# A change to a kernel

A Trainium2 kernel in raw Bass. Each change is traced through the code before it is run; then its result is given, and at the end why.

## The inputs

From the reference program:

~~~python
D_MODEL = 1024
BATCH = 1
SEQ = 512
DEPTH = 2
HEAD_DIM = 64
A_HEADS = 8
B_HEADS = 4
DILATED_CONFIGS = ((128, 1), (512, 4), (2048, 16))
MAX_WINDOW = 2048
Q_BLOCK = 128
A_WIDTH = A_HEADS * HEAD_DIM
B_QK_WIDTH = B_HEADS * 2 * HEAD_DIM
B_V_WIDTH = B_HEADS * 2 * HEAD_DIM
ATTN_IN = 3 * A_WIDTH + 2 * B_QK_WIDTH + B_V_WIDTH
ATTN_OUT = A_WIDTH + B_V_WIDTH
ATTN_SPLITS = (A_WIDTH, 2 * A_WIDTH, 3 * A_WIDTH, 3 * A_WIDTH + B_QK_WIDTH, 3 * A_WIDTH + 2 * B_QK_WIDTH)
LRU_WIDTH = D_MODEL
LRU_BLOCKS = 8
LRU_BLOCK_WIDTH = LRU_WIDTH // LRU_BLOCKS
LRU_C = 8.0
REC_CONV = 4
FFN_DIM = 3 * D_MODEL
FFN_CONV = 3
N_EVEN = (DEPTH + 1) // 2
N_ODD = DEPTH // 2
NORM_EPS = 1e-6
NEG_INF = -1e30
CHUNK = 64
A_HEADS_2 = 4
A_W = A_HEADS_2 * HEAD_DIM
A_LEFT_CHUNKS = 8
A_MAX_REL = 128
B_Q_LORA = 256
B_KV_LORA = 128
B_NOPE = 64
B_ROPE = 32
B_V = 64
ROPE_THETA = 10000.0
C_HEADS = 4
C_W = C_HEADS * HEAD_DIM
FORGET_BIAS_MEAN = 3.0
CONV_CH = 256
CONV_K = 31
N_BRANCH = 4
def setup_inputs(seed=0):
    out = dict(first_inputs(seed))
    for name, value in second_inputs(seed + 1).items():
        if name != "x":
            out[name + "_2"] = value
    return out
def setup_inputs(seed=0):
    import zlib
    import numpy as np
    out = dict(_drawn_inputs(seed))
    spreads = {}
    factors = {'a_q_norm': 8.0,
     'a_k_norm': 8.0,
     'b_q_norm': 3.624,
     'b_k_norm': 3.981,
     'b_sub_norm': 3.399,
     'b_lam_q1': 8.0,
     'rec_norm': 4.439,
     'rec_gate_a_b': 8.0,
     'rec_gate_x_b': 8.0,
     'ffn_conv_b': 4.51,
     'b_gate_2': 8.0,
     'rel_bias_2': 5.346,
     'g_q_lat_2': 8.0,
     'g_kv_lat_2': 8.0,
     'b_dw_2': 4.952,
     'g_conv_ln_2': 9.099,
     'b_conv_ln_2': 26.928,
     'b_forget_2': 34.472,
     'g_ffn_2': 2.755}
    for name, (base, spread) in spreads.items():
        noise = np.random.default_rng([zlib.crc32(name.encode()), seed]).standard_normal(out[name].shape)
        drawn = base * np.exp(spread * noise) if base else spread * noise
        out[name] = __import__('jax').numpy.asarray(drawn.astype(out[name].dtype))
    for name, factor in factors.items():
        out[name] = (out[name] * factor).astype(out[name].dtype)
    return out
~~~

## The kernel

This version passes the check below. Parts that the changes do not touch are left out, as marked.

~~~python
import math
from contextlib import ExitStack
import numpy as np
import concourse.bass as bass
from concourse import mybir
F32 = mybir.dt.float32
F32R = mybir.dt.float32r
I32 = mybir.dt.int32
ALU = mybir.AluOpType
ACT = mybir.ActivationFunctionType
P = 128
S = 512
NB = 4
# ... lines 14 to 24 left out
    def tick(self, *events, by=1):
        self.n += by
        for event in events:
            self.at[event] = self.n
        return self.sem, by
class Blank:
    def then_inc(self, sem, by):
        pass
    def wait_ge(self, sem, value):
        pass
# ... lines 35 to 41 left out
    def wait_ge(self, signal, event=None):
        value = signal.n if event is None else signal.at[event] if self.counted else signal.at.get(event, 0)
        if self.seen.get(signal, 0) < value:
            self.seen[signal] = value
            self.on.wait_ge(signal.sem, value)
# ... lines 47 to 62 left out
def fixed_tables():
# ... lines 64 to 71 left out
    rope = np.zeros((P, 4), np.float32)
    j = np.arange(16, dtype=np.float32)
    inv = (np.float32(1.0) / (np.float32(10000.0) ** (j / np.float32(16)))).astype(np.float32)
    rope[64:128, 0] = np.tile(inv, 4)
# ... lines 76 to 88 left out
def program(nc, x_in, small_in, fixed_in, heads_in, rel_in, pos_in, out):
    lay, nsmall = small_layout()
    ctx = ExitStack()
    with ctx:
# ... lines 93 to 99 left out
        scratch = nc.dram_tensor("forget", [4, S], F32).ap()
        fgt = sb("fgt", [P, 6, 16])
        tiny = sb("tiny", [P, 256])
        hT = sb("hT", [P, 8, S])
# ... lines 104 to 114 left out
        tmp = sb("tmp", [P, 10, S])
# ... lines 116 to 122 left out
        banks = [ctx.enter_context(nc.psum_tensor(f"ps{i}", [P, S], F32)) for i in range(8)]
# ... lines 124 to 128 left out
        one1024, one256, one128, one1 = (ones[:, i, :] for i in range(4))
        eps = tiny[:, 0:1]
# ... lines 131 to 150 left out
        mean = signal("mean")
        score, turned, mixed = signal("score"), signal("turned"), signal("mixed")
        w_high = signal("w_high")
        high = signal("high")
        squared, rooted = signal("squared"), signal("rooted")
# ... lines 156 to 166 left out
        vec = signal("vec")
# ... lines 168 to 173 left out
        xr = [hi_lo(xs, k) for k in range(8)]
# ... lines 175 to 188 left out
        def mat(name, layer, c0, kn=8, segs=None, lead=()):
            return [(name, (layer,) + lead, P * k, segs or [(c0, c0 + P)]) for k in range(kn)]
# ... lines 191 to 193 left out
        for c in range(8):
            y["first", c] = (hid[:, 8 * (c // 4) + c % 4, :], hid[:, 8 * (c // 4) + 4 + c % 4, :])
        for layer in range(2):
            for c, pair in enumerate([(hid[:, 0, :], hid[:, 2, :]), (hid[:, 1, :], hid[:, 3, :]), hi_lo(hid, 12),
# ... lines 198 to 200 left out
        def attention_steps(stage, units, beside, behind=None):
            n_blocks = NB * units
            steps, later = [], []
            late = None
            for n in range(n_blocks + LAG):
                due, later = later[:1], later[1:]
                if n < n_blocks:
# ... lines 208 to 215 stand in the diff
                        steps.append(("mix", late))
                        later += ends_of(stage, late)
                        late = None
                    steps.append(("unturn", n - LAG))
                    if (n - LAG) % NB == NB - 1:
                        late = (n - LAG) // NB
                steps += (behind or {}).get(n, [])
            if late is not None:
                steps.append(("mix", late))
                later += ends_of(stage, late)
            for i, stage_ in enumerate(later):
                steps += beside.get(n_blocks + LAG + i, [])
# ... lines 228 to 241 stand in the diff
            return [("vb", (half, i, j)) for i in range(2) for j in range(2)]
        def behind_next(p, after):
# ... lines 244 to 250 stand in the diff
        parts0 += [[f] for f in unit_steps(6)] + behind_next(6, unit_steps(7))
        beside0 = {}
        for i, part in enumerate(parts0):
            beside0.setdefault(0 if i < 2 else i - 1 if i < 6 else i - 2, []).extend(part)
# ... lines 255 to 264 stand in the diff
        def qk_ready(n):
            return pairs.index((n // 4, n % 4 // 2)), n % 2
# ... lines 267 to 290 stand in the diff
            return [2 * u % 4, (2 * u + 1) % 4] if u < 4 else [u % 4]
        def blocks_of(u):
            return range(NB * u, NB * u + NB)
        tslots = [btab[:, 0, :], btab[:, 1, :], tmp[:, 8, :], tmp[:, 9, :]]
        def rel_table(k):
            return tmp[:, 1 + k, :]
        rec_banks = (0, 1, 2, 3, 6, 7, 4, 5)
# ... lines 298 to 304 left out
        def tensor(T):
            pe = T.on
            free = [None] * 8
            ring = {"banks": [5, 6, 7], "i": -1}
            def next_bank(key):
                ring["i"] = (ring["i"] + 1) % len(ring["banks"])
                bank_of[key] = ring["banks"][ring["i"]]
                return bank_of[key]
# ... lines 313 to 319 stand in the diff
                    if key not in place:
                        put(key, P, specs[k], (group, k0))
                    slab, at = place[key]
                    wh = w_hi[:, slab % NPAIR, at:at + P]
                    wl = w_lo[:, slab % NPAIR, at:at + P]
                    rh, rl = rhs[k]
                    T.wait_ge(w_low, slab)
                    operand(k)
                    if k == 0:
                        wait_bank(bank)
                    pe.matmul(banks[bank][:], wh, rh, start=(k == 0), stop=False)
                    pe.matmul(banks[bank][:], wh, rl, start=False, stop=False)
                    last = pe.matmul(banks[bank][:], wl, rh, start=False, stop=(k == len(specs) - 1))
# ... lines 333 to 338 stand in the diff
                t.then_inc(*mean.tick(event))
            def x_chunk(m):
                return lambda k: T.wait_ge(low, ("x", m, k))
            def root(m):
                T.wait_ge(summed, (m, 7))
                T.wait_ge(ready, "ones")
                wait_bank(7)
                sum_over(7, ("root", m), one1024, [tmp[:, 0, :]])
                free[7] = (rooted, ("root", m))
            def root_by_token(m):
                T.wait_ge(inverse, ("root", m))
                wait_bank(7)
                for b in range(NB):
                    t = pe.matmul(banks[7][:, b:b + 1], rt[0:1, P * b:P * b + P], ones[0:1, 3, 0:1], start=True, stop=True)
                t.then_inc(*mean.tick(("by_token", m)))
# ... lines 354 to 377 left out
            def scores(stage, n, lanes):
                i = n % NB
                w = P * (i + 1)
                for part in range(len(lanes[0])):
                    for k, mats in enumerate(lanes):
                        q, kk = mats[part]
                        first, last = part == 0, part == len(mats) - 1
# ... lines 385 to 390 left out
            def turn(stage, n):
                i, lam_ = n % NB, is_lam(stage, n // NB)
                for k in range(1 if lam_ else 2):
                    bk = turn_bank(stage, n, k)
                    T.wait_ge(weight, (stage, n, k))
                    T.wait_ge(l_common, "common")
                    wait_bank(bk)
# ... lines 398 to 448 left out
            def qk_turn(p):
# ... lines 450 to 465 left out
            pe.matmul(banks[7][:, 0:2], one1, lp, start=True, stop=True).then_inc(*mean.tick("lam"))
# ... lines 467 to 470 left out
            t.then_inc(*mean.tick("tokens"))
# ... lines 472 to 477 left out
            def y_first(k):
                T.wait_ge(low, ("y", "first", k))
            def out_first(o, k0, k1):
                linear(out_banks[o], ("attn_out", o), mat("attn_w_out", 0, P * o), [y["first", c] for c in range(8)],
                       y_first, k0, k1)
            for what, a in steps0:
# ... lines 484 to 492 left out
                elif what == "score":
                    u = a // NB
                    q, k_ = (u, 4 + u) if u < 4 else (4 + u, 8 + u)
                    if a % NB == 0:
# ... lines 497 to 499 left out
                    scores("first", a, [[(att[64 * h:64 * h + 64, q, :], att[64 * h:64 * h + 64, k_, :])] for h in range(2)])
                elif what == "turn":
                    turn("first", a)
                elif what == "mix":
                    if a < 4:
                        mix("first", a, lambda j, k: att[:, 16 + j, 128 * a + 64 * k:128 * a + 64 * k + 64],
                            lambda j: T.wait_ge(moved if j % 2 else vec, ("va", j)))
                    else:
# ... lines 508 to 531 stand in the diff
                        linear(bank, ("down", L, part, o), mat("ffn_w_down", L, P * o, 24)[12 * part:12 * part + 12],
                               [hi_lo(hid, k) for k in range(12)],
                               lambda k: T.wait_ge(low, ("hid", L, 12 * part + k)))
                        free[bank] = (resid, ("down", L, part, o))
            network(0, 1)
            def rec_0(c):
                bg, bx = 2 * (c % 2), 2 * (c % 2) + 1
                linear(bg, ("rec_g", c), mat("rec_w_in", 0, P * c), xr, x_chunk(2))
                free[bg] = (act, ("rec_g", c))
                if c == 0:
                    root(2)
                linear(bx, ("rec_x", c), mat("rec_w_in", 0, 1024 + P * c), xr, x_chunk(2))
                free[bx] = (taps, ("rec", c))
            def rec_1(c):
                pair = hi_lo(hid, 8 + c % 2)
                for bank, name, gate in ((4, "rec_a", "rec_gate_a_w"), (5, "rec_i", "rec_gate_x_w")):
                    linear(bank, (name, c), [(gate, (0, c), 0, [(0, P)])], [pair], lambda k: T.wait_ge(low, ("rec_x", c)))
                    free[bank] = (act, (name, c))
            def rec_out(o, k0, k1):
                linear(rec_banks[o], ("rec_out", o), mat("rec_w_out", 0, P * o),
                       [(hid[:, c, :], hid[:, 8 + c, :]) for c in range(8)],
                       lambda k: T.wait_ge(pool, ("rec_y", k)), k0, k1)
# ... lines 554 to 564 left out
            def hybrid(L):
                m = 4 + 2 * L
                va_segs = [(512, 768), (1696, 1952)]
                def plain(key, c0=0, segs=None):
                    bk = next_bank(key)
                    linear(bk, key, mat("w_in_2", L, c0, segs=segs), xr, x_chunk(m))
                    return bk
                def c_head(n, c0):
                    bk = plain(("c_head", L, n), c0)
                    free[bk] = (scaled, ("c_head", L, n))
                def gated(n, c):
# ... lines 576 to 589 left out
                for what, a in steps2:
                    if what == "latent":
                        bk = plain(("latent", L, a), (768, 896, 1024)[a])
                        free[bk] = (scaled, ("latent", L, a))
                    elif what == "latent_norms":
                        for which, (lhs, parts) in enumerate(((one256, (0, 1)), (one128, (2,)))):
                            bk = next_bank(("latent_norm", L, which))
                            for n in parts:
                                T.wait_ge(squared, ("latent", L, n))
                            wait_bank(bk)
                            sum_over(bk, ("latent", L, which), lhs, [att[:, 11 + n, :] for n in parts])
                            free[bk] = (rooted, ("latent", L, which))
                    elif what == "rope":
                        bk = plain(("rope", L), segs=[(1952, 1956), 60, (1152, 1184), (1168, 1184), (1152, 1168)])
                        free[bk] = (vec, ("rope", L))
                    elif what == "b_key":
                        bk = next_bank(("b_key", L, a))
# ... lines 607 to 609 left out
                    elif what == "b_query":
                        q0 = 96 * a
                        bk = next_bank(("b_query", L, a))
# ... lines 613 to 616 left out
                    elif what == "b_values":
# ... lines 618 to 624 left out
                        for half in range(2):
                            bk = next_bank(("b_values", L, half))
                            wait_bank(bk)
# ... lines 628 to 638 left out
                    elif what == "d_input":
                        c, half = a
                        bk = plain(("d", L, c, half), (1956, 2212)[half] + P * c)
# ... lines 642 to 648 left out
                    elif what == "conv_var":
                        for c in range(2):
                            T.wait_ge(squared, ("conv", L, c))
# ... lines 652 to 658 left out
                    elif what == "score":
                        u, c = a // NB, a // NB % 2
                        lanes = []
                        for k in range(2):
                            o = 64 * k
                            if u < 2:
                                if a % NB == 0:
                                    T.wait_ge(scaled, ("c_head", L, c))
                                    T.wait_ge(scaled, ("c_head", L, 2 + c))
                                lanes.append([(att[o:o + 64, c, :], att[o:o + 64, 2 + c, :])])
                            elif u < 4:
                                h = 2 * c + k
                                if a % NB == 0:
                                    T.wait_ge(moved, ("b_query", L, h))
                                    T.wait_ge(vec, ("b_query", L, h))
                                    T.wait_ge(moved if h % 2 else vec, ("b_key", L, h))
                                    T.wait_ge(moved if h else vec, ("rope_key", L, h))
                                lanes.append([(att[0:96, 8 + h, :], att[0:96, 12 + h, :])])
                            else:
                                p0 = 64 * k + 32 * c
                                if a % NB == 0:
                                    T.wait_ge(scaled, ("c_head", L, 4 + c))
                                    T.wait_ge(scaled, ("c_head", L, 6 + c))
# ... lines 682 to 687 left out
                    elif what == "mix":
                        u, c = a, a % 2
                        if u in (2, 3):
                            mix(L, u, lambda j, k: att[:, 20 + j // 2, 256 * (j % 2) + 128 * c + 64 * k:
                                                       256 * (j % 2) + 128 * c + 64 * k + 64],
                                lambda j: T.wait_ge(moved if j // 2 else vec, ("b_values", L, j // 2)))
# ... lines 694 to 704 left out
                for part in range(2):
# ... lines 706 to 711 left out
                    for o in range(8):
                        bank = (0, 1, 2, 3)[o % 4]
                        linear(bank, ("down2", L, part, o), mat("w_down_2", L, P * o, 32)[16 * part:16 * part + 16],
                               [hi_lo(hid, k) for k in range(16)],
                               lambda k: T.wait_ge(low, ("hid2", L, 16 * part + k)))
# ... lines 717 to 720 left out
        def scalar(A):
            ac = A.on
            high_done = {"n": 0}
            def slab_high(n):
# ... lines 725 to 727 left out
                ac.activation(w_hi[:, n % NPAIR, :], raw[:, n % NRAW, :], ACT.Copy).then_inc(*w_high.tick(n))
# ... lines 729 to 733 left out
            def unit_weights(group, i):
                while high_done["n"] < opens[group, 0][i] + NPAIR:
                    slab_high(high_done["n"])
                    high_done["n"] += 1
            def square_chunk(m, c):
                gname, g0 = gains[m]
                if m == 0:
                    A.wait_ge(l_x[c // 2], "x")
                    A.wait_ge(l_small, "small")
                else:
                    A.wait_ge(resid, ("chunk", m, c))
                if gname:
                    ac.activation(xr[c][0], hT[:, c, :], ACT.Identity, scale=col(gname, g0 + c)).then_inc(
# ... lines 747 to 753 stand in the diff
                else:
                    if c > 2:
                        A.wait_ge(summed, (m, c - 2))
                    ac.activation(tmp[:, 1 + c % 2, :], hT[:, c, :], ACT.Square).then_inc(*squared.tick(("x", m, c)))
            def root(m):
                A.wait_ge(mean, ("root", m))
                A.wait_ge(ready, "ones")
                if m > 1:
                    A.wait_ge(inverse, ("root", m - 1))
                ac.activation(tmp[:, 3, :], banks[7][:], ACT.Sqrt, bias=eps, scale=1.0).then_inc(*rooted.tick(("root", m)))
            def copy(dst, src, event, scale=1.0):
                ac.activation(dst, src, ACT.Copy, scale=scale).then_inc(*moved.tick(event))
            def take_high(dst, src, event):
                ac.activation(dst, src, ACT.Copy).then_inc(*high.tick(event))
# ... lines 768 to 783 left out
            ac.dma_start(small[:], small_in).then_inc(*l_small.tick("small", by=16))
            for q in range(4):
                ac.dma_start(hT[:, 2 * q:2 * q + 2, :], x_in[:, 2 * q:2 * q + 2, :]).then_inc(*l_x[q].tick("x", by=16))
            ac.dma_start(common[:], fixed_in).then_inc(*l_common.tick("common", by=16))
            ac.dma_start(rp[64:128, :].bitcast(I32), pos_in.broadcast_to([64, S])).then_inc(*l_pos.tick("pos", by=16))
# ... lines 789 to 793 left out
            def qk(p, i, j):
# ... lines 795 to 801 left out
                ac.activation(tmp[:, 4 + i, :], banks[pair_banks[p][i]][:], ACT.Square).then_inc(*squared.tick(("qk", p, i)))
            def qk_root(p):
                A.wait_ge(vec, ("qk_mean", p))
                ac.activation(head_sum[p % 2], head_sum[p % 2], ACT.Sqrt).then_inc(*rooted.tick(("qk", p)))
            def qk_turn(p):
# ... lines 807 to 811 left out
            def values_out(group, event, bank0, dst):
                for b in (1, 3):
                    A.wait_ge(product, (group, "block", b))
                    copy(dst(b), banks[bank0 + b][:], event + (b,), scale=rtok[:, b:b + 1])
            weights("va")
            A.wait_ge(mean, "lam")
            ac.activation(le, banks[7][:, 0:2], ACT.Exp).then_inc(*act.tick("lam"))
            A.wait_ge(mean, "tokens")
            A.wait_ge(ready, "ones")
            ac.activation(rtok, banks[4][:, 0:NB], ACT.Sqrt, bias=eps, scale=1.0).then_inc(*rooted.tick("tokens"))
# ... lines 822 to 830 left out
            for what, a in steps0:
# ... lines 832 to 845 left out
                elif what == "score":
                    rise("first", a)
                elif what == "unturn":
                    unturn("first", a, [0])
                elif what == "mix":
                    A.wait_ge(mixed, ("first", a))
                    if a < 4:
                        take_high(y["first", a][0], banks[4][:], ("y", "first", a))
                    else:
                        if a > 4:
                            A.wait_ge(mean, ("sub", a - 1))
                        ac.activation(tmp[:, 1, :], banks[4][:], ACT.Square).then_inc(*squared.tick(("sub", a)))
                elif what == "submean":
                    A.wait_ge(mean, ("sub", a))
                    if a > 4:
                        A.wait_ge(low, ("y", "first", a - 1))
                    ac.activation(tmp[:, 2, :], banks[7][:], ACT.Sqrt, bias=eps,
                                  scale=1.0).then_inc(*rooted.tick(("sub", a)))
                elif what == "subnorm":
                    A.wait_ge(vec, ("subnorm", a))
                    take_high(y["first", a][0], tmp[:, 2, :], ("y", "first", a))
                elif what == "out":
                    weights(("attn_out", a[0]), a[1])
            for o in range(8):
                weights(("attn_out", o), 7 if o < 6 else 0)
                if o:
# ... lines 872 to 874 left out
            ac.activation(s2, s2, ACT.Exp, scale=-1.0).then_inc(*act.tick("softplus"))
            def network(L, m):
                bc = lay["ffn_conv_b"][0] + 48 * L
                wc = lay["ffn_conv_w"][0] + 144 * L
                for part in range(2):
                    for c in range(12 * part, 12 * part + 12):
                        for half in range(2):
# ... lines 882 to 885 left out
                            A.wait_ge(scaled, ("up", L, c, half))
                            if c >= 3:
                                A.wait_ge(low, ("hid", L, c - 3))
                            ac.activation(tmp[:, 4 + j % 6, :], banks[j % 6][:], ACT.Identity,
                                          bias=small[:, bc + ch:bc + ch + 1],
# ... lines 891 to 893 left out
                        A.wait_ge(taps, ("up", L, c, 0))
                        ac.activation(g, g, ACT.Gelu_apprx_tanh).then_inc(*act.tick(("gelu", L, c)))
# ... lines 896 to 906 left out
            def rec_0(c):
# ... lines 908 to 913 left out
                ac.activation(att[:, c, :], banks[bg][:], ACT.Gelu_apprx_tanh).then_inc(*act.tick(("rec_g", c)))
# ... lines 915 to 921 left out
            def rec_1(c):
# ... lines 923 to 928 left out
                ac.activation(r, banks[4][:], ACT.Tanh, bias=hb[:, c:c + 1], scale=0.5).then_inc(*act.tick(("rec_a", c)))
                A.wait_ge(product, ("rec_i", c))
                ac.activation(gi, banks[5][:], ACT.Tanh, bias=hb[:, 8 + c:9 + c], scale=0.5).then_inc(*act.tick(("rec_i", c)))
                A.wait_ge(vec, "softplus")
                A.wait_ge(act, ("rec_a", c))
                ac.activation(r, r, ACT.Tanh, bias=sp8[:, c:c + 1], scale=sp8[:, c:c + 1]).then_inc(*act.tick(("rec_t", c)))
                A.wait_ge(act, ("rec_t", c))
                ac.activation(u, r, ACT.Sqrt).then_inc(*act.tick(("rec_u", c)))
# ... lines 937 to 955 left out
            ac.activation(rp[64:128, :], tmp[64:128, 4, :], ACT.Sin).then_inc(*act.tick("rope"))
            def hybrid(L):
                m = 4 + 2 * L
                def gated(n, c, i):
# ... lines 960 to 964 left out
                    ac.activation(tmp[:, 6 + i % 2, :], banks[bank_of["gate", L, n, c]][:], ACT.Sigmoid,
                                  bias=col("b_gate", 32 * L + 8 * n + c)).then_inc(*act.tick(("gate", L, n, c)))
# ... lines 967 to 973 left out
                for what, a in steps2:
                    if what == "latent":
                        weights(("latent", L, a))
                        A.wait_ge(scaled, ("latent", L, a))
                        ac.activation(att[:, 11 + a, :], att[:, 8 + a, :], ACT.Square).then_inc(*squared.tick(("latent", L, a)))
                    elif what == "latent_norms":
                        for which in range(2):
                            A.wait_ge(mean, ("latent", L, which))
                            ac.activation(tmp[:, 4 + which, :], banks[bank_of["latent_norm", L, which]][:], ACT.Sqrt,
                                          bias=eps, scale=1.0).then_inc(*rooted.tick(("latent", L, which)))
# ... lines 984 to 992 left out
                    elif what == "b_key":
                        weights(("b_key", L, a))
                        if a % 2:
                            A.wait_ge(product, ("b_key", L, a))
                            copy(att[0:64, 12 + a, :], banks[bank_of["b_key", L, a]][0:64, :], ("b_key", L, a))
                    elif what == "b_values":
                        weights(("b_values", L))
                        A.wait_ge(product, ("b_values", L, 1))
                        copy(att[:, 21, :], banks[bank_of["b_values", L, 1]][:], ("b_values", L, 1))
                    elif what == "b_query":
                        weights(("b_query", L, a))
                        A.wait_ge(product, ("b_query", L, a))
                        copy(att[0:64, 8 + a, :], banks[bank_of["b_query", L, a]][0:64, :], ("b_query", L, a))
                    elif what == "d_input":
                        c, half = a
                        weights(("d", L, c, half))
                        if half:
                            A.wait_ge(scaled, ("d", L, c))
                            ac.activation(tmp[:, 8 + c, :], banks[bank_of["d", L, c, 1]][:], ACT.Tanh, scale=0.5).then_inc(
# ... lines 1012 to 1016 left out
                    elif what == "conv_var":
                        for c in range(2):
                            A.wait_ge(vec, ("centred", L, c))
                            ac.activation(tmp[:, 1 + c, :], dcon[:, c, :], ACT.Square).then_inc(*squared.tick(("conv", L, c)))
                    elif what == "conv_norm":
                        A.wait_ge(mean, ("conv_var", L))
                        ac.activation(tmp[:, 4, :], banks[0][:], ACT.Sqrt, bias=eps, scale=1.0).then_inc(
# ... lines 1024 to 1032 left out
                    elif what == "forget" and a == "f2":
                        A.wait_ge(vec, ("f1", L))
                        ac.activation(fgt[:, 2, :], fgt[:, 2, :], ACT.Exp, scale=-1.0).then_inc(*act.tick(("f2", L)))
                    elif what == "tap" and a[0] == 1 and a[1]:
# ... lines 1037 to 1041 left out
                        ac.activation(z, uu[:, c, 0:S - n], ACT.Copy, scale=col("w_dw", 62 * L + 31 * c + 30 - n)).then_inc(
# ... lines 1043 to 1060 left out
                for part in range(2):
                    for c in range(16 * part, 16 * part + 16):
# ... lines 1063 to 1067 left out
                        ac.activation(b, b, ACT.Square).then_inc(*act.tick(("up2", L, c)))
# ... lines 1069 to 1081 left out
            for c in range(8):
                A.wait_ge(vec, ("final", c))
                ac.dma_start(out[:, c, :], tmp[:, 1 + c, :]).then_inc(*l_out[c].tick("out", by=16))
            for c in range(8):
                A.wait_ge(l_out[c], "out")
        def vector(V):
            ve = V.on
            def chain(t):
                t.then_inc(*step.tick())
# ... lines 1091 to 1093 left out
            def chunk(m, c):
                gname, g0 = gains[m]
                hi, lo = xr[c]
                if m == 0 and c % 2:
                    V.wait_ge(l_x[c // 2], "x")
                    if c > 2:
                        V.wait_ge(summed, (m, c - 2))
                    chain(ve.tensor_tensor(tmp[:, 1 + c % 2, :], hT[:, c, :], hT[:, c, :], ALU.mult))
                    mine = True
                else:
                    mine = False
                if gname:
# ... lines 1106 to 1112 stand in the diff
                        V.wait_ge(squared, ("x", m, c))
                    if c > 1:
                        V.wait_ge(summed, (m, c - 1))
                    else:
                        V.wait_ge(squared, ("x", m, 0))
                    ve.tensor_tensor(tmp[:, 0, :], tmp[:, 0, :], tmp[:, 1 + c % 2, :], ALU.add).then_inc(
                        *summed.tick((m, c)))
            def residual(bank, o, event, m, before, emit=True):
# ... lines 1121 to 1123 left out
                ve.tensor_tensor(hT[:, o, :], banks[bank][:], hT[:, o, :], ALU.add).then_inc(*resid.tick(event, ("chunk", m, o)))
                last_sum[o] = event
            last_sum = [None] * 8
            def root(m):
                V.wait_ge(rooted, ("root", m))
                ve.reciprocal(rt[:], tmp[:, 3, :]).then_inc(*inverse.tick(("root", m)))
            def scale(bank, group, m, event):
                V.wait_ge(product, group)
                V.wait_ge(inverse, ("root", m))
                ve.tensor_tensor(banks[bank][:], banks[bank][:], rt[:], ALU.mult).then_inc(*scaled.tick(event))
            def by_token(m, last_use):
                V.wait_ge(mean, ("by_token", m))
                for event in last_use:
                    V.wait_ge(moved, event)
                ve.tensor_copy(rtok, banks[7][:, 0:NB]).then_inc(*vec.tick(("by_token", m)))
            def values_out(group, event, bank0, dst):
                for b in (0, 2):
                    V.wait_ge(product, (group, "block", b))
                    ve.tensor_scalar(dst(b), banks[bank0 + b][:], rtok[:, b:b + 1], None, ALU.mult).then_inc(
                        *vec.tick(event + (b,)))
            def minimum(stage, n, tables, wait_tables):
                w = P * (n % NB + 1)
                for k in range(2):
# ... lines 1147 to 1153 left out
                    elif stage == 0:
                        V.wait_ge(turned, ("first", 31, 0))
# ... lines 1156 to 1205 left out
            def qk(p, i, j):
# ... lines 1207 to 1210 left out
                V.wait_ge(squared, ("qk", p, i))
# ... lines 1212 to 1219 left out
            def qk_norm(p):
                r = head_sum[p % 2]
                V.wait_ge(rooted, ("qk", p))
# ... lines 1223 to 1231 left out
            def qk_turn(p):
# ... lines 1233 to 1236 left out
                ve.tensor_scalar(att[:, 4 * kind + 2 * half + 1, :], banks[pair_banks[p][1]][:], g, None, ALU.mult).then_inc(
                    *vec.tick(("qk", p, 1)))
            V.wait_ge(rooted, "tokens")
            ve.tensor_scalar(etok, banks[4][:, 0:NB], EPS, EPS, ALU.add, ALU.mult).then_inc(*vec.tick("etok"))
            ve.reciprocal(rtok, rtok).then_inc(*vec.tick(("by_token", 0)))
# ... lines 1242 to 1250 left out
            for what, a in steps0:
# ... lines 1252 to 1257 left out
                elif what == "vb":
                    half, i, j = a
                    if j:
                        V.wait_ge(moved, ("vb", half, i))
                        ve.tensor_scalar(att[:, 21 + 2 * i, 256 * half:256 * half + 256], banks[vb_banks[half, i]][:, 256:512],
                                         rtok[:, 2 * i + 1:2 * i + 2], None, ALU.mult).then_inc(*vec.tick(("vb", half, i)))
                elif what == "score":
                    u = a // NB
                    slots = first_slot(u)
                    tables = [tslots[slots[0]], tslots[slots[-1]]]
                    minimum("first", a, tables, lambda k: V.wait_ge(l_table[slots[k % len(slots)]], ("first", u)))
                elif what == "weigh":
                    weigh("first", a)
                elif what == "unturn":
                    if a < 16:
                        unturn("first", a, 1)
# ... lines 1274 to 1283 stand in the diff
                    take_low(y["first", a], b, ("y", "first", a))
            for o in range(8):
                residual(out_banks[o], o, ("attn", o), 1, ("attn_out", o))
                chunk(1, o)
            def log1p_exp_neg(dst, e_in, x2, r):
                chain(ve.tensor_scalar(r, e_in, 2.0, None, ALU.add))
                V.wait_ge(step)
                chain(ve.reciprocal(r, r))
                V.wait_ge(step)
                chain(ve.tensor_tensor(r, e_in, r, ALU.mult))
                V.wait_ge(step)
                chain(ve.tensor_tensor(x2, r, r, ALU.mult))
                V.wait_ge(step)
                chain(ve.tensor_scalar(dst, x2, LOG1P[8], None, ALU.mult))
# ... lines 1298 to 1316 left out
            def network(L, m):
                wc = lay["ffn_conv_w"][0] + 144 * L
                for part in range(2):
                    for c in range(12 * part, 12 * part + 12):
                        for half in range(2):
# ... lines 1322 to 1326 left out
                            V.wait_ge(act, ("up", L, c, half))
# ... lines 1328 to 1331 left out
                            ve.scalar_tensor_tensor(
                                out=b[:, 2:S], in0=ps[:, 0:S - 2], scalar=small[:, wc + 3 * ch:wc + 3 * ch + 1],
                                in1=b[:, 2:S], op0=ALU.mult, op1=ALU.add).then_inc(*taps.tick(("up", L, c, half)))
                        g, v = tmp[:, 4 + 2 * c % 6, :], tmp[:, 4 + (2 * c + 1) % 6, :]
                        V.wait_ge(act, ("gelu", L, c))
                        V.wait_ge(taps, ("up", L, c, 1))
# ... lines 1338 to 1344 left out
            def rec_0(c):
# ... lines 1346 to 1356 left out
                ve.scalar_tensor_tensor(out=xc[:, 3:S], in0=ps[:, 0:S - 3], scalar=col("rec_conv_w", 4 * c),
                                        in1=xc[:, 3:S], op0=ALU.mult, op1=ALU.add).then_inc(*taps.tick(("rec", c)))
# ... lines 1359 to 1423 left out
            def hybrid(L):
                m = 4 + 2 * L
                def c_head(n):
                    V.wait_ge(product, ("c_head", L, n))
                    V.wait_ge(inverse, ("root", m))
                    ve.scalar_tensor_tensor(out=att[:, n, :], in0=banks[bank_of["c_head", L, n]][:],
                                            scalar=-0.125 if n % 4 < 2 else 1.0, in1=rt[:], op0=ALU.mult,
                                            op1=ALU.mult).then_inc(*scaled.tick(("c_head", L, n)))
# ... lines 1432 to 1438 left out
                def gated(n, c, i):
# ... lines 1440 to 1462 left out
                for what, a in steps2:
                    if what == "latent":
                        V.wait_ge(product, ("latent", L, a))
                        ve.tensor_tensor(att[:, 8 + a, :], banks[bank_of["latent", L, a]][:], rt[:], ALU.mult).then_inc(
                            *scaled.tick(("latent", L, a)))
# ... lines 1468 to 1480 left out
                    elif what == "rope":
                        bk = bank_of["rope", L]
                        scale(bk, ("rope", L), m, ("rope", L))
                        V.wait_ge(scaled, ("rope", L))
                        ve.tensor_scalar(fx, banks[bk][0:4, :], b_forget, None, ALU.add).then_inc(*vec.tick(("forget", L)))
# ... lines 1486 to 1489 left out
                            ve.tensor_copy(att[0:64, 12 + a, :], banks[bank_of["b_key", L, a]][0:64, :]).then_inc(
                                *vec.tick(("b_key", L, a)))
                    elif what == "b_values":
                        V.wait_ge(product, ("b_values", L, 0))
                        ve.tensor_copy(att[:, 20, :], banks[bank_of["b_values", L, 0]][:]).then_inc(*vec.tick(("b_values", L, 0)))
# ... lines 1495 to 1785 left out
        for engine in (tensor, scalar, vector, gpsimd, sync):
# ... lines 1787 to 1844 left out
    for i, at, width, (name, lead, k0, segs) in pieces:
# ... lines 1846 to 1857 left out
~~~

## The check

Each version is built for the chip and then run in the instruction-level simulator with its race detector on. The run must end, and the outputs must be finite and agree with the reference within bounds. A version can fail by a data race, a semaphore race, a deadlock, NaN or inf, wrong values, a read of memory that it has not written, or a refusal by the build. The simulator fills memory that was never written with NaN and refuses most reads of bytes that still belong to an earlier tile.

## Change 1, to the kernel above

~~~diff
--- before.py
+++ after.py
@@ -208,8 +208,8 @@
                     steps.append(("score", n))
                 if 0 <= n - 1 < n_blocks:
                     steps.append(("weigh", n - 1))
+                steps += beside.get(n, [])
                 steps += due
-                steps += beside.get(n, [])
                 if n >= LAG:
                     steps.append(("turn", n - LAG))
                     if late is not None:
@@ -228,14 +228,14 @@
                 steps.append(stage_)
             return steps
         def ends_of(stage, u):
-            return [("submean", u), ("subnorm", u)] if stage == "first" and u >= 4 else []
+            return [("submean", u), ("subrec", u), ("subnorm", u)] if stage == "first" and u >= 4 else []
         def is_lam(stage, u):
             return stage == "first" and u >= 4
         def turn_bank(stage, n, k):
-            return 2 + ((k + n) % 2 if is_lam(stage, n // NB) else k)
+            return 2 + k
         pairs = [(0, 0), (1, 0), (0, 1), (1, 1), (2, 0), (3, 0), (2, 1), (3, 1)]
-        pair_banks = [((5, 6), (7, 5), (6, 7))[p % 3] for p in range(8)]
-        vb_banks = {(0, 0): 5, (0, 1): 6, (1, 0): 6, (1, 1): 5}
+        pair_banks = [(5, 6), (7, 2)] + [((5, 6), (7, 5), (6, 7))[p % 3] for p in range(6)]
+        vb_banks = {(0, 0): 7, (0, 1): 6, (1, 0): 5, (1, 1): 6}
         def unit_steps(p):
             return [("qk", (p, i, j)) for i in range(2) for j in range(2)]
         def vb_steps(half):
@@ -244,7 +244,8 @@
             return [[after[0], ("qk_root", p), ("qk_norm", p)], [after[1], ("qk_turn", p)], [after[2]], [after[3]]]
         before0 = unit_steps(0)
         for p in range(2):
-            before0 += [f for part in behind_next(p, unit_steps(p + 1)) for f in part]
+            after = unit_steps(p + 1)
+            before0 += after[:1] + [("qk_root", p), ("qk_norm", p)] + after[1:] + [("qk_turn", p)]
         parts0 = []
         for p, after in ((2, unit_steps(3)), (3, unit_steps(4)), (4, unit_steps(5)), (5, vb_steps(0))):
             parts0 += behind_next(p, after)
@@ -255,10 +256,11 @@
         last_vb = vb_steps(1)
         beside0[22] = [last_vb[0], ("qk_root", 7), ("qk_norm", 7)]
         beside0[23] = [("qk_turn", 7), last_vb[1]]
-        beside0[25], beside0[26] = last_vb[2:3], last_vb[3:]
-        out_banks = (5, 6, 0, 1, 2, 3, 4, 7)
-        early0 = {27: [(0, 0, 4)], 28: [(1, 0, 4)], 29: [(0, 4, 5), (1, 4, 5)], 30: [(0, 5, 6), (1, 5, 6)], 32: [(2, 0, 4)],
-                  33: [(3, 0, 4), (0, 6, 7), (1, 6, 7)], 34: [(2, 4, 7), (3, 4, 7)], 35: [(4, 0, 7), (5, 0, 7)]}
+        beside0[24], beside0[25] = last_vb[2:3], last_vb[3:]
+        out_banks = (5, 6, 7, 0, 1, 2, 4, 3)
+        early0 = {26: [(0, 0, 4)], 27: [(1, 0, 4)], 28: [(0, 4, 5), (1, 4, 5)], 29: [(2, 0, 5)],
+                  30: [(0, 5, 6), (1, 5, 6), (2, 5, 6)], 32: [(3, 0, 5)], 33: [(4, 0, 5)],
+                  34: [(0, 6, 7), (1, 6, 7), (2, 6, 7), (3, 5, 7), (4, 5, 7)], 35: [(5, 0, 7)], 36: [(7, 0, 7)]}
         for n, v in early0.items():
             beside0[n] = [("out", a) for a in v]
         steps0 = attention_steps("first", 8, beside0)
@@ -267,24 +269,24 @@
         forget = ["gather"] + [None] * 5 + ["f0", "f1", "f2", "f3", "f4", "back"] + [None] * 5 + ["sums"]
         tap_list = [("tap", (c, n)) for n in range(31) for c in range(2)]
         c_heads = {4: 1184, 6: 1440, 5: 1312, 7: 1568}
-        beside2 = {0: [("latent", 0)], 1: [("latent", 1)], 2: [("latent", 2)], 3: [("latent_norms", 0), ("rope", 0)],
-                   4: [("latent_parts", 1), ("b_key", 0), ("b_key", 1)], 5: [("latent_parts", 0), ("b_values", 0)],
-                   6: [("b_query", 0), ("b_query", 1)], 7: [("b_key", 2), ("b_key", 3)], 8: [("b_query", 2), ("b_query", 3)],
-                   9: [("d_input", (0, 0))], 10: [("d_input", (0, 1))], 11: [("c_head", 4)], 12: [("c_head", 6)],
-                   13: [("d_input", (1, 0))], 14: [("d_input", (1, 1))], 15: [("c_head", 5)], 16: [("c_head", 7)],
-                   25: [("gated", (1, 0)), ("gated", (1, 1))]}
-        for c in range(8):
-            beside2[17 + c] = [("gated", (0, c))]
+        beside2 = {0: [("latent", 0), ("latent", 1)], 1: [("latent", 2)], 2: [("latent_norms", 0), ("rope", 0)],
+                   3: [("latent_parts", 1), ("d_input", (0, 0))], 4: [("latent_parts", 0), ("d_input", (0, 1))],
+                   5: [("b_key", 0), ("b_key", 1), ("b_values", 0), ("b_query", 0)],
+                   6: [("b_query", 1), ("b_key", 2), ("b_key", 3)], 7: [("d_input", (1, 0))], 8: [("d_input", (1, 1))],
+                   9: [("b_query", 2), ("b_query", 3)], 10: [("c_head", 4)], 11: [("c_head", 6)], 12: [("gated", (0, 0))],
+                   13: [("c_head", 5)], 14: [("c_head", 7)]}
+        for n, g in enumerate([(0, c) for c in range(1, 8)] + [(1, c) for c in range(4)]):
+            beside2[15 + n] = [("gated", g)]
         behind2 = {}
         for i, f in enumerate(forget):
             if f:
-                behind2.setdefault(8 + i * 8 // len(forget), []).append(("forget", f))
-        for i, f in enumerate(tap_list[:26]):
-            behind2.setdefault(16 + i * 10 // 26, []).append(f)
+                behind2.setdefault(4 + i * 8 // len(forget), []).append(("forget", f))
+        for i, f in enumerate(tap_list[:44]):
+            behind2.setdefault(10 + i * 16 // 44, []).append(f)
         steps2 = attention_steps("second", 6, beside2, behind2)
-        rest = tap_list[26:]
-        for i, (n, c) in enumerate([(1, c) for c in range(2, 8)] + [(2, c) for c in range(5)]):
-            steps2 += rest[max(0, 4 * i - 8):max(0, 4 * i - 4)] + [("gated", (n, c))]
+        rest = tap_list[44:]
+        for i, (n, c) in enumerate([(1, c) for c in range(4, 8)] + [(2, c) for c in range(5)]):
+            steps2 += rest[2 * i:2 * i + 2] + [("gated", (n, c))]
         steps2 += [("conv_mean", 0), ("gated", (2, 5)), ("conv_var", 0), ("gated", (2, 6)), ("conv_norm", 0), ("gated", (2, 7)),
                    ("conv_out", 0)]
         def first_slot(u):
@@ -313,7 +315,7 @@
             def wait_bank(bank):
                 if free[bank] is not None:
                     T.wait_ge(*free[bank])
-            def linear(bank, group, specs, rhs, operand, k0=0, k1=None):
+            def linear(bank, group, specs, rhs, operand, k0=0, k1=None, between=None):
                 k1 = len(specs) if k1 is None else k1
                 for k in range(k0, k1):
                     key = (group, k)
@@ -333,6 +335,8 @@
                     done = ([group] if k == len(specs) - 1 else []) + ([("slab", slab)] if key in closes else [])
                     if done:
                         last.then_inc(*product.tick(*done))
+                    if between:
+                        between(k)
             def sum_over(bank, event, lhs, rhs):
                 for i, r in enumerate(rhs):
                     t = pe.matmul(banks[bank][:], lhs, r, start=(i == 0), stop=(i == len(rhs) - 1))
@@ -508,24 +512,34 @@
                         mix("first", a, lambda j, k: att[:, 20 + j, 128 * (a - 4):128 * (a - 4) + 128],
                             lambda j: T.wait_ge(vec, ("vb", (a - 4) // 2, j // 2)))
                 elif what == "submean":
-                    bk = 7
+                    bk = 3
                     T.wait_ge(squared, ("sub", a))
                     wait_bank(bk)
                     sum_over(bk, ("sub", a), one128, [tmp[:, 1, :]])
                     free[bk] = (rooted, ("sub", a))
                 elif what == "out":
                     out_first(*a)
-            for c, o in enumerate(range(8)):
-                out_first(o, 7 if o < 6 else 0, 8)
+            for o in range(8):
+                out_first(o, 0 if o == 6 else 7, 8)
                 free[out_banks[o]] = (resid, ("attn", o))
+            def square_sum(k):
+                for c in [k - 1] if 0 < k < 7 else [6, 7] if k else []:
+                    T.wait_ge(squared, ("x", 1, c))
+                    if c == 0:
+                        wait_bank(7)
+                    t = pe.matmul(banks[7][:], one1024, tmp[:, c % 3, :], start=(c == 0), stop=(c == 7))
+                    t.then_inc(*mean.tick(*([("square", c)] + ([("root", 1)] if c == 7 else []))))
+                free[7] = (rooted, ("root", 1))
             def network(L, m):
                 for part in range(2):
                     for c in range(12 * part, 12 * part + 12):
                         for half in range(2):
                             bank = (2 * c + half) % 6
-                            linear(bank, ("up", L, c, half), mat("ffn_w_up", L, P * (c + 24 * half)), xr, x_chunk(m))
+                            first = c == 0 and half == 0
+                            linear(bank, ("up", L, c, half), mat("ffn_w_up", L, P * (c + 24 * half)), xr, x_chunk(m),
+                                   between=square_sum if first and m == 1 else None)
                             free[bank] = (taps, ("up", L, c, half))
-                            if c == 0 and half == 0:
+                            if first and m != 1:
                                 root(m)
                     for o in range(8):
                         bank = (0, 1, 2, 3)[o % 4]
@@ -747,7 +761,10 @@
                         *high.tick(("x", m, c)))
                 if m == 0 and c % 2:
                     return
-                if c == 0:
+                if m == 1:
+                    A.wait_ge(mean, ("square", c - 3) if c > 2 else "tokens")
+                    ac.activation(tmp[:, c % 3, :], hT[:, c, :], ACT.Square).then_inc(*squared.tick(("x", m, c)))
+                elif c == 0:
                     if m:
                         A.wait_ge(mean, ("root", m - 1) if m > 1 else "tokens")
                     ac.activation(tmp[:, 0, :], hT[:, c, :], ACT.Square).then_inc(*squared.tick(("x", m, c)))
@@ -1106,7 +1123,7 @@
                     V.wait_ge(high, ("x", m, c))
                     ve.scalar_tensor_tensor(out=lo, in0=hT[:, c, :], scalar=col(gname, g0 + c), in1=hi.bitcast(F32),
                                             op0=ALU.mult, op1=ALU.subtract).then_inc(*low.tick(("x", m, c)))
-                if c:
+                if c and m != 1:
                     if mine:
                         V.wait_ge(step)
                     else:
@@ -1274,10 +1291,12 @@
                 elif what == "mix":
                     if a < 4:
                         take_low(y["first", a], banks[4][:], ("y", "first", a))
+                elif what == "subrec":
+                    V.wait_ge(rooted, ("sub", a))
+                    chain(ve.reciprocal(tmp[:, 2, 0:256], tmp[:, 2, 0:256]))
                 elif what == "subnorm":
                     b = tmp[:, 2, :]
-                    V.wait_ge(rooted, ("sub", a))
-                    chain(ve.reciprocal(b, b))
+                    chain(ve.reciprocal(b[:, 256:S], b[:, 256:S]))
                     V.wait_ge(step)
                     ve.scalar_tensor_tensor(out=b, in0=banks[4][:], scalar=gs, in1=b, op0=ALU.mult, op1=ALU.mult).then_inc(
                         *vec.tick(("subnorm", a)))
~~~

### Trace

1. Hunks in order.
 - `attention_steps`: `beside` now precedes `due`.
 - `ends_of` gains `subrec`; `turn_bank` becomes `2 + k`; `pair_banks` and `vb_banks` are reassigned.
 - `before0` interleaves the first two pairs differently.
 - `beside0`, `out_banks` and `early0` are moved.
 - `beside2`, `behind2`, `rest` and the tail of `steps2` are respread.
 - `linear` gains `between`, called after each k.
 - Tensor `submean` uses bank 3 instead of 7; the out loop changes; `square_sum` replaces `root(1)` on bank 7.
 - Scalar `square_chunk` for m == 1 squares into `tmp[:, c % 3, :]`.
 - Vector `chunk` skips the running sum for m == 1.
 - Vector `subrec` and `subnorm` split the reciprocal of `tmp[:, 2, :]` at column 256.

2. Step order. `due` holds one element per trip, and a unit gives three elements every four trips, so the queue does not grow. LAG is set in left-out lines. The old table ran to trip 35 with two end steps, which is consistent with LAG = 2; the new one runs to 36 with three. With that value unit 4 (blocks 16 to 19) has `late` set at trip 21, mix at 22, submean at 23, subrec at 24 and subnorm at 25. Units 5 and 6 have submean at 27 and 31. Unit 7 has mix after the loop and ends at 34, 35 and 36, so `beside0[36]` is emitted.

3. Does `turn_bank = 2 + k` keep bank 3 free for the mean? For u >= 4, `turn` runs `range(1 if lam_ else 2)`, so only k = 0 and bank 2. Unit 3 used bank 3 earlier, and `submean` calls `wait_bank(bk)` before writing. The write side closes there.

4. Pair banks. Pairs 0 and 1 get (5, 6) and (7, 2); pairs 2 to 7 get (5,6), (7,5), (6,7), (5,6), (7,5), (6,7). Pair 7 therefore ends in banks 6 and 7. Its `qk_turn` is in `beside0[23]`, where vector runs `ve.tensor_scalar(att[...], banks[pair_banks[p][1]][:], g, ...)` with bank 7: that bank holds a 128 x 512 block of signed query or key values. The `vb` steps that remain, half 1, use banks 5 and 6. The next printed writer of bank 7 is `out` 2, at trip 29.

5. Who reads the mean that is now in bank 3? Tensor: `bk = 3`, then `sum_over(bk, ("sub", a), one128, [tmp[:, 1, :]])`, ticking `mean` at ("sub", a). Scalar, with no hunk over it: `A.wait_ge(mean, ("sub", a))`, then `ac.activation(tmp[:, 2, :], banks[7][:], ACT.Sqrt, bias=eps, ...)`. The hunk headers show no edit between old lines 754 and 1106, and this line lies near 862. So ScalarE is released by the bank-3 sum and takes the square root of bank 7.

6. Following the first trip of that read, unit 4 at trip 23. The bytes are pair 7's signed values, not a mean of squares. With eps added, roughly half the elements stay below zero, and their square root is NaN. `tmp[:, 2, :]` then goes through `subrec` and `subnorm` on vector (`in1=b`, multiplied with bank 4), and `take_high(y["first", a][0], tmp[:, 2, :], ...)` carries it into y and so into `attn_out`. No printed line writes bank 7 with non-negative data beforehand. The left-out PE `qk_turn` lines could write bank 7, but vector's read of it as a query/key chunk makes signed data the plain reading.

7. Middle and last trips of the same read. At trip 27 bank 7 still holds pair 7. PE then writes it for `out` (2, 0, 5) at trip 29; `free[7]` no longer names `rooted`, so that write has no direct wait on ScalarE's read. Whether the score banks' frees order it indirectly is in left-out lines, so a race there is possible rather than shown. At trips 31 and 34 bank 7 holds the unfinished output sum of chunk 2, again signed.

8. Is the split reciprocal itself ordered? `subrec` waits `rooted` ("sub", a), and `subnorm` chains the second half, then `V.wait_ge(step)` takes the latest count, covering both halves. Columns 0:256 and 256:512 are disjoint. Closed by that wait.

9. `square_chunk` for m == 1. Chunks 0, 1 and 2 take `tmp` slots 0, 1 and 2; chunk 3 waits `mean` ("square", 0) before reusing slot 0; chunk 7 waits ("square", 4) for slot 1. Earlier users of slots 1 and 2 belong to subnorm 7, and chunk 0 waits `resid`, which needs `attn_out` 0 complete with ("y", "first", 7). Those reuses are ordered. Vector's running sum is skipped by `if c and m != 1`, so nothing else reads the slots as partial sums.

10. `square_sum` run by hand. `between(0)`: the list is empty, yet the last line sets `free[7] = (rooted, ("root", 1))`. `between(1)`: c = 0, waits `squared` ("x", 1, 0), then `wait_bank(7)` executes `T.wait_ge(rooted, ("root", 1))`. Scalar's `root(1)` ticks that only after `A.wait_ge(mean, ("root", 1))`, which PE ticks at c == 7, behind this wait in its own queue. `at[event]` holds the full count in the counted build, and nothing earlier on PE could have seen that value. PE and ScalarE then wait on each other for ever. The resid wait that should guard bank 7 is also lost by that overwrite.

11. The `early0` accumulations. Chunk 2 in bank 7 gets k ranges 0–5, 5–6, 6–7 and 7–8; chunk 6 is complete in the last loop with `0 if o == 6`; chunk 7 gets 0–7 at trip 36 in bank 3, after submean 7 at 34, whose `free[3]` names `rooted`. Each k is covered once.

12. The hybrid respread. `tap_list[:44]` plus 18 in `rest` over nine gated steps makes 62, the whole list. All eight chunks of gates 0, 1 and 2 appear once. The buffers behind these steps are mostly in left-out lines.

13. Weighing. Two defects stand on printed lines. The square root of bank 7 comes in attention, at the first lambda unit, and yields NaN on any schedule because the contents are signed. The circular wait of step 10 is certain too, but PE meets it only at the start of `network(0, 1)`, after the NaN has been written. A race on bank 7 near trip 29 is possible and also later. The forecast is NaN on the way, with the hang as the nearest rival should the run report only stalls.

Verdict before the run: it produces NaN or inf (chance of passing: 2 in 100).

### Result

The version failed with a data race.

~~~text
PsumBankConflict: PSUM bank conflict (core 0): Activation READ(ps7) and the earlier DVE READ(ps7) both use PSUM bank 7, partitions 0-31, and nothing orders them: the earlier instruction is DVE instruction #308 and engine Activation is only synchronized with DVE instructions through #302.
Prior Instruction I-5232 : DVE TensorScalarPtr wait:S[turned]>=53 out=[dt.float32@att_set+7680:[[16384, 128], [1, 512]]] in=[dt.float32@ps7_set:[[512, 128], [1, 512]], dt.float32@small_set+11:[[737, 128], [1, 1]]] op0=AluOpType.mult reverse0=False op1=AluOpType.bypass reverse1=False apply_transpose=False is_tensor_scalar_addr=False is_scalar_tensor_tensor=False is_tensor_tensor_scan=False negate_second_output=False  update:S[vec]++1
Current Instruction I-1389 : ACT Activation wait:S[mean]>=3 out=[dt.float32@tmp_set+1024:[[5120, 128], [1, 512]]] in=[dt.float32@ps7_set:[[512, 128], [1, 512]], dt.float32@tiny_set:[[256, 128], [1, 1]], 1, 0] func=ActivationFunctionType.Sqrt  update:S[rooted]++1
~~~

## Trying a fix

Step 5: I-1389 writes `tmp_set+1024` from bank 7, beside pair 7's I-5232 (DVE #308, synchronized through #302). ScalarE must read bank 3, where the mean lies. Step 10's `free[7]` overwrite must come last; chunk 7's `weights` must start at 7, matching TensorE.

~~~diff
--- before.py
+++ after.py
@@ -530,5 +530,6 @@
                     t = pe.matmul(banks[7][:], one1024, tmp[:, c % 3, :], start=(c == 0), stop=(c == 7))
                     t.then_inc(*mean.tick(*([("square", c)] + ([("root", 1)] if c == 7 else []))))
-                free[7] = (rooted, ("root", 1))
+                if k == 7:
+                    free[7] = (rooted, ("root", 1))
             def network(L, m):
                 for part in range(2):
@@ -877,5 +878,5 @@
                     if a > 4:
                         A.wait_ge(low, ("y", "first", a - 1))
-                    ac.activation(tmp[:, 2, :], banks[7][:], ACT.Sqrt, bias=eps,
+                    ac.activation(tmp[:, 2, :], banks[3][:], ACT.Sqrt, bias=eps,
                                   scale=1.0).then_inc(*rooted.tick(("sub", a)))
                 elif what == "subnorm":
@@ -885,5 +886,5 @@
                     weights(("attn_out", a[0]), a[1])
             for o in range(8):
-                weights(("attn_out", o), 7 if o < 6 else 0)
+                weights(("attn_out", o), 0 if o == 6 else 7)
                 if o:
                     square_chunk(1, o - 1)
~~~

The `mean` wait now covers the bank that ScalarE reads, and `free[3]` holds back the next TensorE write there. With `free[7]` left alone until k is 7, the first square sum waits for `resid` of chunk 2, which comes earlier, so the circle is gone. Starting `weights` at 7 adds no wait on later TensorE work, as far as the left-out helper can be inferred. The remaining risk is the hybrid respread, whose buffers are mostly left out. A pass is somewhat likelier than not. Chance of passing: 72 in 100.

The patched version passed the check.

The pass bears out the patch as a whole: it cures the fault, adds no wait at the bank read and gives up no part of the change. It does not prove each hunk alone, and it was not run on a chip. "`weights` must start at 7" is unproven: it rests on the left-out body of `weights`, and the printed lines show only that TensorE opens chunk 7's last piece with k0 = 7.

## Why change 1 failed

The `mean` wait is met by the bank-3 sum, before which `wait_bank(bk)` now waits for bank 3 and no longer for bank 7, so it says nothing of VectorE's last read of bank 7.

In the passing kernel `bk = 7` made the sum write the bank that ScalarE read, after `wait_bank(bk)`. That likely carried the order after VectorE's last read; the `free[7]` lines for the pairs are left out.

The rule comes from the message and from the Trainium skill's PSUM page, which states that a ScalarE read and a VectorE read of one bank and quadrant at once raise an error and mostly return wrong data. On a chip the result would be wrong even without overlap, since the root is taken of query or key values (not run).

The trace in hindsight. Steps 4 and 5 found both accesses, and step 5 found the stale `banks[7][:]`, but neither compared them. Step 6 went straight to the value, and step 7 looked for a race only with the PE write near trip 29. Step 13 then called a race "possible and also later". No step weighed one engine's read against another's.

The printed `ve.tensor_scalar(..., banks[pair_banks[p][1]][:], ...)` in `beside0[23]` falls in the same trip as submean of unit 4, by step 2's own count. ScalarE's only printed wait there, for unit 4, is on `mean`. The PSUM page counts read against read, so the conflict comes at the read itself, before any NaN.

NaN from signed contents remains likely, not run. Step 10's circular wait holds by the code, also not run. The patched version does not have it: `if k == 7:` lets `wait_bank(7)` at `c == 0` meet the `resid` entry instead.

To carry over. When a change moves a PSUM result to another bank, check every engine's reader of the old bank: a stale reader can lose its ordering against the old bank's other users, and on trn2 even two unordered reads of one bank and quadrant by different engines conflict.
